# A change to a kernel

A Trainium2 kernel in raw Bass. Each change is traced through the code before it is run; then its result is given, and at the end why.

## The inputs

From the reference program:

~~~python
D_MODEL = 2048
BATCH = 1
SEQ = 256
DEPTH = 1
GRID_W = 64
CTX_LEN = 256
EPS = 1e-6
A_WIDTH = D_MODEL // 2
A_HEAD = 64
A_HEADS = A_WIDTH // A_HEAD
A_DECAY_RANK = 64
A_ICLR_RANK = 64
A_LN_EPS = 64e-5
B_WIDTH = D_MODEL // 2
B_HEADS = 4
B_KEY = B_WIDTH // 2
B_DK = B_KEY // B_HEADS
B_DV = B_WIDTH // B_HEADS
B_GATE_RANK = 16
B_GATE_NORM = 16.0
B_CHUNK = 64
IN_SIZES = (3 * A_WIDTH, A_WIDTH, 2 * A_DECAY_RANK, 2 * A_ICLR_RANK,
            B_KEY, B_KEY, B_WIDTH, B_WIDTH, 2 * B_GATE_RANK, D_MODEL, D_MODEL)
P_IN = 3 * A_WIDTH + A_WIDTH + 2 * A_DECAY_RANK + 2 * A_ICLR_RANK + 2 * B_KEY + 2 * B_WIDTH + 2 * B_GATE_RANK + 2 * D_MODEL
_first_inputs = first_inputs
_narrow_inputs = first_inputs
DEPTH_2 = 2
HEAD_DIM = 128
ROPE_THETA = 10000.0
NORM_EPS = 1e-6
A_HEADS_2 = 8
A_WIDTH_2 = A_HEADS_2 * HEAD_DIM
DIL_CONFIGS = ((128, 1), (512, 4), (2048, 16))
B_VDIM = 2 * HEAD_DIM
B_WIDTH_2 = B_HEADS * B_VDIM
Q_BLOCK = 128
C_HEADS = D_MODEL // HEAD_DIM
def setup_inputs(seed=0):
    out = dict(first_inputs(seed))
    for name, value in second_inputs(seed + 1).items():
        if name != "x":
            out[name + "_2"] = value
    return out
def setup_inputs(seed=0):
    import zlib
    import numpy as np
    out = dict(_drawn_inputs(seed))
    spreads = {}
    factors = {'norm_ab_2': 4.393, 'subln_ab_2': 8.0, 'norm_c_2': 8.0, 'final_norm_2': 2.84}
    for name, (base, spread) in spreads.items():
        noise = np.random.default_rng([zlib.crc32(name.encode()), seed]).standard_normal(out[name].shape)
        drawn = base * np.exp(spread * noise) if base else spread * noise
        out[name] = __import__('jax').numpy.asarray(drawn.astype(out[name].dtype))
    for name, factor in factors.items():
        out[name] = (out[name] * factor).astype(out[name].dtype)
    return out
~~~

## The kernel

This version passes the check below. Parts that the changes do not touch are left out, as marked.

~~~python
import itertools
import math
from contextlib import ExitStack
import concourse.bass as bass
from concourse import mybir
F32 = mybir.dt.float32
F32R = mybir.dt.float32r
ALU = mybir.AluOpType
ACT = mybir.ActivationFunctionType
AX = mybir.AxisListType
P = 128
T = 256
# ... lines 13 to 17 left out
C = 64
# ... lines 19 to 21 left out
GH = 4
# ... lines 23 to 30 left out
S_MERGE = S_GLA + U_GLA * GH
# ... lines 32 to 45 left out
for _name, _w in (("norm_g", KT), ("b_mod", 48), ("final_g", KT), ("norm_ab", KT), ("norm_c", KT),
                  ("final_norm", KT), ("b_norm_g", 2), ("subln", 2), ("gk_b", 8), ("lam", 4), ("cond", 32)):
    PV[_name] = slice(_n, _n + _w)
# ... lines 49 to 52 left out
CN = {}
_n = 0
for _name, _w in (("ident", P), ("mean", P), ("head", P), ("keep", 512), ("strict", 2 * C), ("incl", 2 * C),
                  ("one", 4 * C), ("merge", 4 * C), ("last", 2 * C), ("eye", C), ("gmask", 2 * P)):
    CN[_name] = slice(_n, _n + _w)
    _n += _w
NCN = _n
CN2 = {"cos": slice(0, 512), "sin": slice(512, 1024), "dil": slice(1024, 1024 + 384), "caus": slice(1408, 1408 + 384)}
NCN2 = 1408 + 384
def build(nc, stream, narrow, xT, par, pair_par, gk_w, consts, consts2, outT):
    ctx = ExitStack()
    with ctx:
# ... lines 65 to 81 left out
        ps = ctx.enter_context(nc.psum_tensor("ps", [P, 8, 512], F32))
# ... lines 83 to 86 left out
            def wait(self, eng, value):
                eng.wait_ge(self.sem, value + self.base)
# ... lines 89 to 136 left out
        def split_lo(pool, slot, s):
# ... lines 138 to 142 left out
            nc.gpsimd.tensor_tensor(wlo[slot], raw[slot], whi[slot].bitcast(F32), ALU.subtract).then_inc(lo_done, 1)
# ... lines 144 to 173 left out
        both = slice(0, 2)
# ... lines 175 to 190 left out
        W = work_stack.enter_context(nc.sbuf_tensor("W", [P, WORK], F32))
# ... lines 192 to 195 left out
        sq = W[:, 9728:9728 + 2048].rearrange("p (b s t) -> p b s t", b=4, s=2)
# ... lines 197 to 249 left out
        def sp_start(sp):
            for n in range(4):
                k = slice(n * KT // 4, (n + 1) * KT // 4)
# ... lines 253 to 287 left out
        def pe_norm(pe, k):
            pe.wait_ge(s_sqd if k % 2 else s_sqa, k // 2 + 1)
            j = k % 4
            nc.tensor.matmul(ps[32 * j:32 * j + 32, 7, :], meanw[:, 0:32], sq[:, j], start=k < 4, stop=k >= KT - 4)\
# ... lines 292 to 344 left out
        def dve_group_mod(dve, q):
            dve.wait_ge(s_turn, q + 1)
            bias = pv[:, PV["b_mod"]].unsqueeze(2).broadcast_to([P, 48, 2])
            rows = ps[:, 6, 0:4 * KT].rearrange("p (n c) -> p n c", c=2)
            g = pv[:, PV["norm_g"]].unsqueeze(2).broadcast_to([P, KT, 2])
            for half in range(2):
                n = slice(KT * half + GT * q, KT * half + GT * q + GT)
                nc.vector.tensor_tensor(mod_v[:, n, :], rows[:, n, :], bias[:, n, :], ALU.add).then_inc(s_mod, 1)
            dve.wait_ge(s_mod, 2 * q + 2)
            n, kk = slice(KT + GT * q, KT + GT * q + GT), slice(GT * q, GT * q + GT)
# ... lines 355 to 361 left out
        def dve_hl(dve, k):
            for s in range(2):
                dve.wait_ge(s_xn, 2 * k + s + 1)
                dve.wait_ge(s_hhi, 2 * k + s + 1)
                nc.vector.scalar_tensor_tensor(alo[:, s, k, :], xin[:, s, k, :], mod_v[:, k, s:s + 1],
                                               ahi[:, s, k, :].bitcast(F32), ALU.add, ALU.subtract).then_inc(s_hlo, 1)
# ... lines 368 to 370 left out
        def act_mod(act):
            for k in range(0, KT, 2):
# ... lines 373 to 376 left out
                nc.scalar.activation(sq[:, k % 4], xin[:, :, k, :], ACT.Square).then_inc(s_sqa, 1)
# ... lines 378 to 400 left out
        def dve_mod(dve):
            for k in range(1, KT, 2):
# ... lines 403 to 406 left out
                nc.vector.tensor_tensor(sq[:, k % 4], xin[:, :, k, :], xin[:, :, k, :], ALU.mult).then_inc(s_sqd, 1)
# ... lines 408 to 423 left out
        def pe_lora(pe, kt):
            half, k = kt // UK, kt % UK
            ends = dict(start=kt == 0, stop=False), dict(start=False, stop=kt == KT - 1)
# ... lines 427 to 430 left out
            cols = slice(NARROW * k, NARROW * k + P)
            nc.tensor.matmul(ps[:, 4, :], nhi[:, half, cols], ahi[:, :, kt, :], **ends[0])
            nc.tensor.matmul(ps[:, 4, :], nhi[:, half, cols], alo[:, :, kt, :], start=False, stop=False)
            ins = nc.tensor.matmul(ps[:, 4, :], nlo[:, half, cols], ahi[:, :, kt, :], **ends[1])
# ... lines 435 to 437 left out
            for t in range(2):
                out, slot = ps[:, 2 + t, :], 2 * half + t
                nc.tensor.matmul(out, whi[slot][:, k, :], ahi[:, :, kt, :], **ends[0])
                nc.tensor.matmul(out, whi[slot][:, k, :], alo[:, :, kt, :], start=False, stop=False)
                ins = nc.tensor.matmul(out, wlo[slot][:, k, :], ahi[:, :, kt, :], **ends[1])
# ... lines 443 to 453 left out
        def pool_narrow(pool, n):
            pool.wait_ge(nhi_done, n + 1)
            nc.gpsimd.tensor_tensor(nlo[:, n, 0:NW], nraw[n], nhi[:, n, 0:NW].bitcast(F32), ALU.subtract).then_inc(nlo_done, 1)
# ... lines 457 to 463 left out
        def area(cols):
            a = place[0]
            place[0] += cols
            assert place[0] <= WORK, place[0]
            return W[:, a:a + cols]
# ... lines 469 to 478 left out
        TA, CW = MB, YY
# ... lines 480 to 511 left out
        keep = cns[:, CN["keep"]]
        ORDER = ((4, 5, 6, 7, 0, 1, 2, 3), (7, 6, 5, 4, 3, 2, 1, 0))
        LEVELS = 5
        names = ("pst_in:16 hp:3 pad_k:2 pad_v:2 pad_r:1 conv_k:12 conv_v:12 conv_r:9 kk:1 kksq:1 "
                 "nrm_mm:1 lnn:1 rsn:1 kkn_ok:1 lora_mm:4 tw_ok:2 ta_ok:2 logw:1 cw:2 exps:2 ar_ok:4 dec_ok:3 "
                 "be1:1 be_ok:1 kd:1 kd2:1 ka_ok:1 rho_ok:1 bon1:1 bon_ok:1 zc:1 tz:1 z_ok:1 bonus_mm:1 bonp_ok:1 "
                 "prod_b:1 prod_a:1 prod_k:2 prod_q:2 ev_mb:2 ev_x1:2 ev_x:2 ev_mk:2 ev_q:2 "
                 "t_mm:10 xt_ev:10 y_mm:9 y_ev:9 x_mm:8 x_up:8 xtf_mm:1 xtf:2 "
                 "bt_mm:2 kt_mm:2 vt_mm:1 bt_ok:2 kt_ok:2 vt_ok:1 rhs_mm:8 rhs_ev:8 u_mm:8 u_ev:8 s_mm:7 st_ok:13 "
                 "kept:12 rho_mm:4 taken:7 out_mm:1 ys1:1 ys_ok:1 mean_mm:1 dev_ok:1 dsq:1 var_mm:1 lnv:1 rsv:1 y1:1 y2:1 pair_done:1 "
# ... lines 522 to 533 left out
        def side(n):
            return slice(C * n, C * n + C)
        def quarter(n, d):
            return slice(C * n + H * d, C * n + H * d + H)
        def cell(h, a, b=0):
            o = (h * 4 + a * 2 + b) * C
            return slice(o, o + C)
        def chunk(c):
            return slice(C * c, C * c + C)
        H = C // 2
        def cell_x(d, h, a, e):
            o = (((h * 2 + a) * 2 + d) * 2 + e) * C
            return slice(o, o + C)
# ... lines 547 to 608 left out
        def both_ways(q):
            for d in range(2):
                c = ORDER[d][q]
# ... lines 612 to 617 left out
        def pe_inverse(pe, i, feed):
# ... lines 619 to 687 left out
            def to_tokens(lv):
# ... lines 689 to 699 left out
                else:
                    R["ev_q"].wait(pe, i * 2 + 2)
                    R["conv_v"].wait(pe, i * 12 + 12)
                    turned(vc).then_inc(R["vt_mm"].sem, 1)
# ... lines 704 to 769 left out
        def pe_scan(pe, i, feed):
# ... lines 771 to 775 left out
            def taken_in(q):
                for d, h, tile, b, a, e, cols in both_ways(q):
                    ins = nc.tensor.matmul(ps[side(e), 2 + h, 0:C], MK[side(b), d, cell(h, a, e)], VT[side(b), tile, side(h)],
                                           start=True, stop=q == 0, skip_group_check=True)
                return ins
            fills = FILL if j < PAIRS else FILL_LAST
            R["vt_ok"].wait(pe, i + 1)
# ... lines 783 to 787 left out
            for q in range(8):
                old = ST[:, q % 2]
                if q:
                    R["taken"].wait(pe, i * 7 + q)
                    R["st_ok"].wait(pe, i * 13 + 2 * q - 1)
                    apart(pe)
                    for d, h, tile, b, a, e, cols in both_ways(q):
                        ins = nc.tensor.matmul(ps[side(e), 2 + h, 0:C], AL[side(h), d, cols], old[side(h), d],
                                               start=False, stop=True, skip_group_check=True)
# ... lines 797 to 808 left out
                if q >= 4:
                    for d, h, tile, b, a, e, cols in both_ways(q):
                        ins = nc.tensor.matmul(ps[side(h), 6 + d, cols], old[side(h), d], RHO[side(h), d, cols],
                                               start=q == 4, stop=False, skip_group_check=True)
                    ins.then_inc(R["rho_mm"].sem, 1)
                if q < 7:
                    for d, h, tile, b, a, e, cols in both_ways(q):
                        nc.tensor.matmul(ps[side(h), 4 + d, 0:C], KTK[side(b), d, tile, side(h)], VT[side(b), tile, side(h)],
                                         start=True, stop=False, skip_group_check=True)
# ... lines 818 to 823 left out
                if q < 7:
                    for d, h, tile, b, a, e, cols in both_ways(q):
                        ins = nc.tensor.matmul(ps[side(h), 4 + d, 0:C], BT[side(b), d, tile, side(h)], UU[side(b), side(h)],
                                               start=False, stop=True, skip_group_check=True)
                    ins.then_inc(R["s_mm"].sem, 1)
                    taken_in(q + 1).then_inc(R["taken"].sem, 1)
                if q >= 4:
                    R["rho_mm"].wait(pe, i * 4 + q - 3)
                    apart(pe)
                    for d, h, tile, b, a, e, cols in both_ways(q):
                        nc.tensor.matmul(ps[side(h), 6 + d, cols], VT[side(b), tile, side(h)], BKR5[side(b), h, 1, d, tile],
                                         start=False, stop=False, skip_group_check=True)
                        ins = nc.tensor.matmul(ps[side(h), 6 + d, cols], UU[side(b), side(h)], BKR5[side(b), h, 0, d, tile],
                                               start=False, stop=q == 7, skip_group_check=True)
# ... lines 838 to 929 left out
        def act_inverse(act, i):
# ... lines 931 to 942 left out
            R["z_ok"].wait(act, i)
# ... lines 944 to 982 left out
            nc.scalar.activation(zs, zt, ACT.Tanh, scale=0.5).then_inc(R["tz"].sem, 1)
            turned(5, 0)
            R["vt_mm"].wait(act, i + 1)
            nc.scalar.activation(VT, ps[:, 7, :].rearrange("p (c f) -> p c f", c=4), ACT.Copy).then_inc(R["vt_ok"].sem, 1)
            turned(5, 1)
        def act_scan(act, i):
# ... lines 989 to 995 left out
            def kept(q):
                R["st_ok"].wait(act, i * 13 + 2 * q - 1)
# ... lines 998 to 1077 left out
        def dve_lo(dve, j, n):
# ... lines 1079 to 1082 left out
            nc.vector.tensor_tensor(low, raw[s % RING], high.bitcast(F32), ALU.subtract).then_inc(lo_done, 1)
        def eight(v):
            return v.rearrange("p (c t) -> p c t", c=8)
        def bc8(mask):
            return mask.unsqueeze(1).broadcast_to([P, 8, C])
# ... lines 1088 to 1120 left out
        def dve_decay(dve, j):
# ... lines 1122 to 1125 left out
            nc.vector.tensor_tensor_scan(CW[:, 0, :], keep, TW[:, 0, :], 0.0, ALU.mult, ALU.add).then_inc(R["cw"].sem, 1)
            nc.vector.tensor_tensor_scan(CW[:, 1, ::-1], keep, TW[:, 1, ::-1], 0.0, ALU.mult, ALU.add)\
# ... lines 1128 to 1132 left out
        def dve_conv_v(dve, j):
            if j:
                R["vt_mm"].wait(dve, j)
# ... lines 1136 to 1140 left out
        def dve_key_lo(dve, j):
            R["ksh"].wait(dve, j + 1)
            nc.vector.tensor_tensor(key_lo, halves[j % 2], key_hi.bitcast(F32), ALU.subtract).then_inc(R["ksl"].sem, 1)
# ... lines 1144 to 1147 left out
        def dve_beta(dve, j):
# ... lines 1149 to 1152 left out
            nc.vector.scalar_tensor_tensor(BE, TA, 1.0, kkn.unsqueeze(1).broadcast_to([P, 2, 512]), ALU.add, ALU.mult)\
# ... lines 1154 to 1162 left out
        def dve_keyed_ways(dve, j):
            R["kd"].wait(dve, j + 1)
            nc.vector.tensor_tensor(TA, TA, kc.unsqueeze(1).broadcast_to([P, 2, 512]), ALU.mult).then_inc(R["kd2"].sem, 1)
# ... lines 1166 to 1169 left out
        def dve_alpha(dve, j):
# ... lines 1171 to 1174 left out
            for d in range(2):
                at, before = (slice(1, C), slice(0, C - 1)) if d == 0 else (slice(0, C - 1), slice(1, C))
                nc.vector.scalar_tensor_tensor(eight(AL[:, d, :])[:, :, at], eight(CW[:, d, :])[:, :, before], -1.0,
                                               k8[:, :, at], ALU.mult, ALU.mult).then_inc(R["ar_ok"].sem, 1)
                edge = slice(0, 1) if d == 0 else slice(C - 1, C)
                nc.vector.tensor_scalar(eight(AL[:, d, :])[:, :, edge], k8[:, :, edge], -1.0, None, ALU.mult)\
                    .then_inc(R["ar_ok"].sem, 1)
        def dve_rho(dve, j):
            DECS = decays[j % 2]
            R["conv_r"].wait(dve, j * 9 + 9)
            nc.vector.tensor_tensor(halves[j % 2].rearrange("p (d t) -> p d t", d=2), CW[:, :, 0:T],
                                    rc.unsqueeze(1).broadcast_to([P, 2, T]), ALU.mult).then_inc(R["rho_ok"].sem, 1)
            ends = eight(CW[:, 0, :])[:, :, C - 1]
            nc.vector.tensor_copy(DECS[:, 0:4, 0], ends[:, 4:8]).then_inc(R["dec_ok"].sem, 1)
            nc.vector.tensor_copy(DECS[:, 4:8, 0], ends[:, 0:4]).then_inc(R["dec_ok"].sem, 1)
# ... lines 1190 to 1206 left out
        def dve_gated(dve, i):
# ... lines 1208 to 1210 left out
            nc.vector.scalar_tensor_tensor(ydev, ydev, pp[:, PP["ln_g"]:PP["ln_g"] + 1], yrs, ALU.mult, ALU.mult)\
                .then_inc(R["y1"].sem, 1)
            R["y1"].wait(dve, i + 1)
# ... lines 1214 to 1217 left out
            R["z_ok"].wait(dve, i + 1)
# ... lines 1219 to 1222 left out
        def dve_inverse(dve, i, conv_v):
# ... lines 1224 to 1226 left out
            def one_head(h):
                return slice(2 * h * P, 2 * h * P + 2 * P)
            def masked(out, bank, h, mask, signal):
                nc.vector.tensor_tensor(out[:, :, one_head(h)].rearrange("p d (c t) -> p d c t", c=4),
                                        ps[:, bank, :].rearrange("p (d c t) -> p d c t", d=2, c=4),
                                        mask.unsqueeze(2).broadcast_to([P, 2, 4, C]), ALU.mult).then_inc(R[signal].sem, 1)
            def queried(h):
                R["prod_q"].wait(dve, i * 2 + h + 1)
                nc.vector.tensor_tensor(BKR[:, 512 * h:512 * h + 512].rearrange("p (d x t) -> p d x t", d=2, x=4),
                                        ps[:, 7, :].rearrange("p (d x t) -> p d x t", d=2, x=4),
                                        incl.unsqueeze(2).broadcast_to([P, 2, 4, C]), ALU.mult)\
# ... lines 1238 to 1243 left out
            if i:
                R["mh"].wait(dve, i)
                nc.vector.tensor_tensor(sum_lo, ysum, sum_hi.bitcast(F32), ALU.subtract).then_inc(R["ml"].sem, 1)
            R["prod_a"].wait(dve, i + 1)
            for h in range(2):
                nc.vector.tensor_tensor(X_heads[:, h], ps[:, 4 + h, :].rearrange("p (d a t) -> p d a t", d=2, a=2),
                                        one.unsqueeze(2).broadcast_to([P, 2, 2, P]), ALU.mult).then_inc(R["ev_x1"].sem, 1)
            R["ev_x1"].wait(dve, i * 2 + 2)
            for d in range(2):
                x = X_ways[:, d].rearrange("p c (e t) -> p c e t", e=2)
                nc.vector.tensor_tensor(x, x, eye.unsqueeze(1).unsqueeze(1).broadcast_to([P, 4, 2, C]), ALU.add)\
# ... lines 1255 to 1264 left out
            for lv in range(1, LEVELS):
                for d in range(2):
                    R["y_mm"].wait(dve, i * 9 + (lv - 1) * 2 + d + 1)
                    nc.vector.tensor_tensor(YY[:, d, 0:T].rearrange("p (b c t) -> p b c t", b=2, c=4),
                                            ps[:, 2 + 2 * d:4 + 2 * d, 0:P].rearrange("p b (c t) -> p b c t", c=4),
                                            merge[:, lv - 1, d].unsqueeze(1).unsqueeze(1).broadcast_to([P, 2, 4, H]),
                                            ALU.mult).then_inc(R["y_ev"].sem, 1)
                if lv == 1 and i:
                    R["vh"].wait(dve, i)
                    R["ysq"].wait(dve, i)
                    nc.vector.tensor_tensor(sum_lo, ytmp, sum_hi.bitcast(F32), ALU.subtract).then_inc(R["dsq"].sem, 1)
                if lv == 2 and i:
                    dve_gated(dve, i - 1)
                if lv == 3:
                    R["bh"].wait(dve, i + 1)
                    nc.vector.tensor_tensor(sum_lo, bon, sum_hi.bitcast(F32), ALU.subtract).then_inc(R["bl"].sem, 1)
# ... lines 1281 to 1295 left out
            R["tz"].wait(dve, i + 1)
            nc.vector.scalar_tensor_tensor(zs, zs, 1.0, zt, ALU.add, ALU.mult).then_inc(R["z_ok"].sem, 1)
# ... lines 1298 to 1304 left out
        def dve_scan(dve, i):
# ... lines 1306 to 1308 left out
            def state(q):
                R["s_mm"].wait(dve, i * 7 + q + 1)
                if q == 0:
                    nc.vector.tensor_tensor(ST[:, 1], ps[:, 4:6, 0:C],
                                            decays[i % 2][:, 0, :].unsqueeze(2).broadcast_to([P, 2, C]), ALU.mult)\
                        .then_inc(R["st_ok"].sem, 1)
                else:
                    R["kept"].wait(dve, i * 12 + 2 * q)
                    for d in range(2):
                        nc.vector.scalar_tensor_tensor(ST[:, (q + 1) % 2, d, :], ps[:, 4 + d, 0:C],
                                                       decays[i % 2][:, q, d:d + 1], SD[:, d, :], ALU.mult, ALU.add)\
                            .then_inc(R["st_ok"].sem, 1)
# ... lines 1321 to 1377 left out
            dve_scaled_keys(dve, 0)
            dve_bonus_in(dve, 0)
            conv_v = dve_conv_v(dve, 0)
            for i in range(PAIRS):
                dve_inverse(dve, i, conv_v)
                if i == PAIRS - 1:
                    dve_gate_weights(dve, 0)
                conv_v = dve_scan(dve, i)
        place[0] = 2048
        YB = area(KT // 2 * T).rearrange("p (k t) -> p k t", t=T)
        VF = area(1024)
        GL = area(1024).rearrange(dd, d=2)
        GE = area(1024).rearrange(dd, d=2)
        GC = area(1024).rearrange(dd, d=2)
        QD = area(512).rearrange(dd, d=2)
        KI = area(512).rearrange(dd, d=2)
        KS = area(1024).rearrange(dd, d=2)
        VTG = area(1024).rearrange("p (c f) -> p c f", c=4)
        KST = area(1024).rearrange("p (d c f) -> p d c f", d=2, c=4)
        AT = area(512).rearrange("p (d c t) -> p d c t", d=2, c=2)
        SG = area(1024).rearrange("p (b d v) -> p b d v", b=2, d=2)
        zg = area(512)
# ... lines 1400 to 1410 stand in the diff
                     (s_rstd, 1), (s_lcp, 3), (s_pads, 1), (s_masks, 16)))
        free.extend((handle, U_MOD // DEEP * 16) for handle in mraw_in)
        free.extend((handle, 16) for handle in s_x + nraw_in)
        retire(R)
        G = counts("g", names, GH)
        y16 = W[:, 0:KT * T].rearrange("p (k t) -> p k t", k=KT)
        Y_PARTS = (slice(0, 4), slice(4, 8), slice(8, 12), slice(12, 14), slice(14, 16))
        def q_held(i):
            return ps[:, 4, T:] if i else ps[:, 0, 0:T]
        def z_held(i, n):
            return ps[:, 0, T:] if i == 0 and n == 0 else ps[:, 4, T * n:T * n + T]
        def y_high(act, n):
            k = Y_PARTS[n]
            nc.scalar.activation(ahi[:, 1, k, :], y16[:, k, :], ACT.Copy).then_inc(M["yhi"].sem, 1)
        def y_low(dve, n):
            k = Y_PARTS[n]
            M["yhi"].wait(dve, n + 1)
            nc.vector.tensor_tensor(alo[:, 1, k, :], y16[:, k, :], ahi[:, 1, k, :].bitcast(F32), ALU.subtract)\
                .then_inc(M["ylo"].sem, 1)
        def pe_gates(pe, i):
            G["gw_ok"].wait(pe, 2 * i + 2)
            for d in range(2):
# ... lines 1433 to 1437 left out
                    next(feed)
            fill(4)
            R["ys1"].wait(pe, PAIRS)
            pe_gates(pe, 0)
            R["ys_ok"].wait(pe, PAIRS)
            nc.tensor.matmul(ps[:, 3, 0:T], headw, ysum, start=True, stop=True).then_inc(R["mean_mm"].sem, 1)
            fill(4)
            R["dsq"].wait(pe, PAIRS)
            nc.tensor.matmul(ps[:, 3, T:], headw, ytmp, start=True, stop=True).then_inc(R["var_mm"].sem, 1)
            for _ in feed:
                pass
            R["lnv"].wait(pe, PAIRS)
        def pe_gla(pe, feed):
            for i in range(GH):
                def tile(k, out, sel):
                    mm_tile(pe, S_GLA, i, U_GLA, k, out, sel)
                def next_v(u):
                    s = S_GLA + (i + 1) * U_GLA + u
                    mm_unit(pe, s % RING, s, ps[:, 1, :], both, UK * u, u == 0, u == 1)
                if i == 0:
                    pe_gla_first(pe, feed)
                else:
# ... lines 1460 to 1466 stand in the diff
                G["qd_ok"].wait(pe, i + 1)
                G["ki_ok"].wait(pe, i + 1)
                if i:
                    G["lns"].wait(pe, i)
                for d in range(2):
                    for c in range(2):
                        t = slice(P * c, P * c + P)
                        ins = nc.tensor.matmul(ps[:, 7, (2 * d + c) * P:(2 * d + c) * P + P], KI[:, d, t], QD[:, d, t],
                                               start=True, stop=True)
                ins.then_inc(G["att_mm"].sem, 1)
                tile(10, ps[:, 4, T:], 0)
                G["vf_ok"].wait(pe, 2 * i + 2)
                G["gl1"].wait(pe, 2 * i + 2)
                for c in range(4):
                    for m in range(2):
                        o = (c % 2) * T + m * P
                        ins = nc.tensor.transpose(ps[:, 5 + c // 2, o:o + P], VF[:, m * 512 + c * P:m * 512 + c * P + P],
                                                  ident)
                ins.then_inc(G["vt_mm"].sem, 1)
                G["ks_ok"].wait(pe, i + 1)
                for d in range(2):
                    for c in range(4):
                        ins = nc.tensor.transpose(ps[:, 2 + d, c * P:c * P + P], KS[:, d, c * P:c * P + P], ident)
                ins.then_inc(G["kst_mm"].sem, 1)
                if i + 1 < GH:
                    next_v(0)
                G["at_ok"].wait(pe, 2 * i + 2)
                G["vt_ok"].wait(pe, i + 1)
                if i:
                    G["head_done"].wait(pe, i)
                else:
                    G["z_ok"].wait(pe, 2)
                for m in range(2):
                    for d in range(2):
                        for c in range(2):
                            o = m * T + P * c
# ... lines 1503 to 1532 stand in the diff
                G["sq"].wait(pe, i + 1)
                for m in range(2):
                    ins = nc.tensor.matmul(ps[:, 7, 0:T], meanw, sqg[:, m * T:m * T + T], start=m == 0, stop=m == 1)
                ins.then_inc(G["ms_mm"].sem, 1)
        def act_gla(act):
            for i in range(GH):
                def hi(*ks):
                    for k in ks:
                        s = S_GLA + i * U_GLA + k
                        split_hi(act, s % RING, s)
                def values(n):
                    act.wait_ge(unit_used, S_GLA + i * U_GLA + (2, 10)[n])
                    if i:
                        G["vt_mm"].wait(act, i)
                    nc.scalar.activation(VF[:, 512 * n:512 * n + 512], ps[:, (1, 3)[n], :], ACT.Copy).then_inc(G["vf_ok"].sem, 1)
                if i == 0:
                    act_ysum(act, PAIRS - 1)
                values(0)
                if i:
                    hi(6, 7, 8)
                hi(9)
# ... lines 1554 to 1568 left out
                nc.scalar.activation(QD, GC[:, :, 0:T], ACT.Exp, scale=1.0 / 16).then_inc(G["eq"].sem, 1)
                nc.scalar.activation(KI, GC[:, :, 0:T], ACT.Exp, scale=-1.0 / 16).then_inc(G["ekn"].sem, 1)
                for d in range(2):
                    end = GC[:, d, (C - 1 if d == 0 else 0)::C]
# ... lines 1573 to 1578 left out
                if i == GH - 1:
# ... lines 1580 to 1582 left out
                if i == GH - 1:
                    G["head_done"].wait(act, GH - 1)
                    G["const"].wait(act, 2 + GH - 1)
# ... lines 1586 to 1588 left out
                for n in range(2):
                    nc.scalar.activation(zg[:, T * n:T * n + T], z_held(i, n), ACT.Tanh, scale=0.5).then_inc(G["tz"].sem, 1)
                if i + 1 < GH:
                    hi(15)
                G["vt_mm"].wait(act, i + 1)
                nc.scalar.activation(VTG.rearrange("p c f -> p (c f)"), ps[:, 5:7, :].rearrange("p b n -> p (b n)"),
                                     ACT.Copy).then_inc(G["vt_ok"].sem, 1)
                G["kst_mm"].wait(act, i + 1)
                nc.scalar.activation(KST.rearrange("p d c f -> p (d c f)"), ps[:, 2:4, :].rearrange("p b n -> p (b n)"),
                                     ACT.Copy).then_inc(G["kst_ok"].sem, 1)
                if i + 1 < GH:
                    hi(16)
                G["o_mm"].wait(act, i + 1)
                nc.scalar.activation(sqg, ps[:, 0, :], ACT.Square).then_inc(G["sq"].sem, 1)
                if i + 1 < GH:
                    hi(17)
                G["ms_mm"].wait(act, i + 1)
                nc.scalar.activation(rsg, ps[:, 7, 0:T], ACT.Ln, bias=kst_[:, 3:4], scale=KT * P / 256.0)\
                    .then_inc(G["lns"].sem, 1)
                G["lns"].wait(act, i + 1)
                nc.scalar.activation(rsg, rsg, ACT.Exp, scale=-0.5).then_inc(G["rs"].sem, 1)
        def pool_gla(pool):
            with pool.Fori(0, GH) as i:
                for k in range(U_GLA):
                    split_lo(pool, (S_GLA + k + LEAD) % RING, (i, U_GLA, S_GLA + k + LEAD))
        def dve_gate_weights(dve, i):
# ... lines 1615 to 1620 left out
            nc.vector.tensor_copy(gkw[0:32, :].rearrange("p (d n) -> p d n", d=2), gw4[0:32, :, P * i:P * i + P])\
                .then_inc(G["gw_ok"].sem, 1)
            nc.vector.tensor_copy(gbias[:, 0:2].unsqueeze(2), gk_b[:, :, i:i + 1]).then_inc(G["gw_ok"].sem, 1)
        def dve_gla(dve):
            nc.vector.memset(kst_[:, 3:4], EPS).then_inc(G["const"].sem, 1)
            nc.vector.tensor_scalar(small[:, 68:70], pv[:, PV["b_norm_g"]], 0.5, None, ALU.mult).then_inc(G["const"].sem, 1)
            dve_ysum(dve, PAIRS - 1)
            dve_ydev(dve, PAIRS - 1, 3)
            G["const"].wait(dve, 2)
            for i in range(GH):
                G["gw_ok"].wait(dve, 2 * i + 2)
                G["gabs"].wait(dve, 2 * i + 2)
                for d in range(2):
                    nc.vector.tensor_scalar(GL[:, d, :], ps[:, 5 + d, :], gbias[:, d:d + 1], 0.0, ALU.add, ALU.min)\
                        .then_inc(G["gl1"].sem, 1)
                G["gl1"].wait(dve, 2 * i + 2)
                G["gln"].wait(dve, i + 1)
                nc.vector.tensor_tensor(GL, GL, GE, ALU.subtract).then_inc(G["gl2"].sem, 1)
                G["gl2"].wait(dve, i + 1)
                nc.vector.tensor_tensor_scan(GC[:, 0, :], keep, GL[:, 0, :], 0.0, ALU.mult, ALU.add)\
                    .then_inc(G["gc"].sem, 1)
                nc.vector.tensor_tensor_scan(GC[:, 1, ::-1], keep, GL[:, 1, ::-1], 0.0, ALU.mult, ALU.add)\
# ... lines 1643 to 1652 stand in the diff
                G["eq"].wait(dve, i + 1)
                dve.wait_ge(unit_used, i * U_GLA + (S_GLA + 4))
                nc.vector.scalar_tensor_tensor(QD, QD, P ** -0.5, q_held(i).unsqueeze(1).broadcast_to([P, 2, T]),
                                               ALU.mult, ALU.mult).then_inc(G["qd_ok"].sem, 1)
                G["ekn"].wait(dve, i + 1)
                dve.wait_ge(unit_used, i * U_GLA + (S_GLA + 8))
                nc.vector.tensor_tensor(KI, KI, ps[:, 2, 0:T].unsqueeze(1).broadcast_to([P, 2, T]), ALU.mult)\
                    .then_inc(G["ki_ok"].sem, 1)
                G["eks"].wait(dve, i + 1)
                nc.vector.tensor_tensor(KS, KS, ps[:, 2, :].unsqueeze(1).broadcast_to([P, 2, 512]), ALU.mult)\
                    .then_inc(G["ks_ok"].sem, 1)
                if i == GH - 1:
                    y_low(dve, 0)
                    y_low(dve, 1)
                G["att_mm"].wait(dve, i + 1)
                for d in range(2):
                    nc.vector.scalar_tensor_tensor(AT[:, d], ps[:, 7, d * T:d * T + T].rearrange("p (c t) -> p c t", c=2),
                                                   3e38, gmask[:, d].unsqueeze(1).broadcast_to([P, 2, P]), ALU.min,
                                                   ALU.mult).then_inc(G["at_ok"].sem, 1)
                if i == GH - 1:
                    y_low(dve, 2)
                    y_low(dve, 3)
                G["tz"].wait(dve, 2 * i + 2)
                for n in range(2):
                    z = zg[:, T * n:T * n + T]
                    nc.vector.scalar_tensor_tensor(z, z, 1.0, z_held(i, n), ALU.add, ALU.mult).then_inc(G["z_ok"].sem, 1)
# ... lines 1679 to 1696 stand in the diff
                G["z_ok"].wait(dve, 2 * i + 2)
                for m in range(2):
                    nc.vector.tensor_tensor(sqg[:, m * T:m * T + T], ps[:, 0, m * T:m * T + T], rsg, ALU.mult)\
                        .then_inc(G["y1"].sem, 1)
                G["y1"].wait(dve, 2 * i + 2)
                for m in range(2):
                    nc.vector.scalar_tensor_tensor(YB[:, 2 * i + m, :], sqg[:, m * T:m * T + T], small[:, 68 + m:69 + m],
                                                   zg[:, m * T:m * T + T], ALU.mult, ALU.mult)\
                        .then_inc(G["head_done" if m else "const"].sem, 1)
        M = counts("m", "yhi ylo x_in c_in tg m1 m2 mix mhi mlo xr gate_in0 gate_in1 gate_acc gate_mm gate_ok", 1)
        retire(G)
        def act_ysplit(act):
            split_hi(act, (S_MERGE + LEAD) % RING, S_MERGE + LEAD)
            G["head_done"].wait(act, GH)
            G["const"].wait(act, 2 + GH)
            y_high(act, 4)
            split_hi(act, (S_MERGE + 1 + LEAD) % RING, S_MERGE + 1 + LEAD)
        def dve_ysplit(dve):
            y_low(dve, 4)
        work_stack.close()
        XR = ctx.enter_context(nc.sbuf_tensor("XR", [P, KT, T], F32))
        cns2 = sb("cns2", NCN2)
        V = ctx.enter_context(nc.sbuf_tensor("V", [P, 5648], F32))
        mix_stack = ExitStack()
        mhl = mix_stack.enter_context(nc.sbuf_tensor("mhl", [P, 2, KT, T], F32R))
        mhi, mlo = mhl[:, 0], mhl[:, 1]
        graw = [mix_stack.enter_context(nc.sbuf_tensor(f"graw{u}", [P, UK * P], F32)).ap()
                .rearrange("p (k n) -> p k n", k=UK) for u in range(2)]
        vplace = [0]
        def varea(cols):
            a = vplace[0]
            vplace[0] += cols
            assert vplace[0] <= 5648, vplace[0]
            return V[:, a:a + cols]
        tg = varea(1024).rearrange("p (b n) -> p b n", b=2)
        mx = varea(512).rearrange("p (b n) -> p b n", b=2)
        assert M["mix"].base > 1
        def pe_merge(pe):
            G["z_ok"].wait(pe, 2 * GH)
            G["st_ok"].wait(pe, GH * 14)
            with pe.Fori(0, KT // 2) as i:
                for n in range(2):
                    M["mix"].wait(pe, i * 2 + n - 1)
                    b = S_MERGE + U_MERGE * n
                    bank = 4 - 4 * n
                    if n:
                        G["head_done"].wait(pe, GH)
                    mm_tile(pe, b, i, 12, 0, ps[:, bank, 0:T], 0)
                    mm_tile(pe, b, i, 12, 2, ps[:, bank + 1, 0:T], 0)
                    M["gate_ok"].wait(pe, i * 2 + n)
                    for u in range(2):
                        M["ylo"].wait(pe, (2, 5)[u])
                        mm_unit(pe, (b + 4 + u) % RING, i * 12 + (b + 4 + u), ps[:, bank + 2 + u, 0:T], 1, UK * u, True,
                                True)
                    M["gate_acc"].wait(pe, (i * 2 + n + 1) * KT)
                    nc.tensor.matmul(ps[:, 6 - bank, T:T + 1], gacc, kst_[:, 2:3], start=True, stop=True)\
                        .then_inc(M["gate_mm"].sem, 1)
        def act_merge(act):
            with act.Fori(0, KT // 2) as i:
                def hi(*ks):
                    for k in ks:
                        split_hi(act, (S_MERGE + k + LEAD) % RING, (i, 12, S_MERGE + k + LEAD))
                for n in range(2):
                    k = U_MERGE * n
                    bank = 4 - 4 * n
# ... lines 1762 to 1778 left out
        def sp_merge(sp):
            with sp.Fori(0, KT // 2) as i:
                for r in range(2 * U_MERGE):
# ... lines 1782 to 1784 left out
                    if r6 in (2, 3):
                        u = r6 - 2
                        R["pair_done"].wait(sp, PAIRS)
                        G["gl1"].wait(sp, 2 * GH)
# ... lines 1789 to 1798 left out
        def dve_merge(dve):
            with dve.Fori(0, KT // 2) as i:
                for n in range(2):
# ... lines 1802 to 1825 left out
                    nc.vector.tensor_tensor(mlo[:, nsl, :].rearrange("p a t -> p (a t)"), mx[:, n, :],
                                            mhi[:, nsl, :].rearrange("p a t -> p (a t)").bitcast(F32), ALU.subtract)\
# ... lines 1828 to 1834 left out
        def out_phase(name, base, gate, hl, ready, gain, width, split, act_then):
            N = S[name] = counts(name, "done half sq hhi hlo acc accs mm a1 a2 root r tab" + (" x" if base == S_OUT3 else ""), 1)
# ... lines 1837 to 1855 left out
            def act_(act):
                def hi(i, k):
                    split_hi(act, (base + k + LEAD) % RING, (i, RING, base + k + LEAD))
                def tile(i, n):
# ... lines 1860 to 1868 left out
                    if width > T:
                        nc.scalar.activation(sqv[:, n, T:], x, ACT.Square, scale=pv[:, PV["final_g"]][:, g:g + 1])\
                            .then_inc(N["sq"].sem, 2)
                        ins.then_inc(N["sq"].sem, 1)
                    else:
                        ins.then_inc(N["sq"].sem, 3)
                    if not split:
                        N["sq"].wait(act, 3 * g + 3)
# ... lines 1877 to 1898 left out
            def dve_(dve):
                nc.vector.memset(ps[:, 7, 0:width], 0.0).then_inc(N["acc"].sem, 1)
                def pair(i, last=False):
                    for n in range(2):
# ... lines 1903 to 1916 left out
                        if split:
                            done.wait(dve, i * 2 + n + 1)
                            N["hhi"].wait(dve, i * 2 + n + 1)
                            nc.vector.scalar_tensor_tensor(alo[:, 0, gsl, :].rearrange("p a t -> p (a t)"), x, gain[:, gsl],
                                                           ahi[:, 0, gsl, :].rearrange("p a t -> p (a t)").bitcast(F32),
                                                           ALU.mult, ALU.subtract).then_inc(N["hlo"].sem, 1)
                        if last and n:
                            break
                        N["sq"].wait(dve, i * 6 + 3 * n + 3)
# ... lines 1926 to 1962 left out
        def pe_sums(pe, name, width):
# ... lines 1964 to 1966 left out
            N["sq"].wait(pe, 3 * KT)
# ... lines 1968 to 1981 left out
        def dve_tables(dve, name, part):
# ... lines 1983 to 1986 left out
            s2 = held.unsqueeze(1).broadcast_to([P, 2, T])
# ... lines 1988 to 2011 left out
        def dve_after_out1(dve):
            dve_scales(dve, "out1", 2 * T)
            dve_tables(dve, "out1", slice(T, 2 * T))
        def dve_lam(dve):
            L["lex"].wait(dve, 1)
            nc.vector.tensor_tensor(lamv[:, 4:5], lamv[:, 3:4], lamv[:, 2:3], ALU.subtract).then_inc(L["d"].sem, 1)
# ... lines 2018 to 2025 left out
        def dve_after_out2(dve):
            dve_scales(dve, "out2", T)
            dve_tables(dve, "out2", slice(0, T))
# ... lines 2029 to 2037 left out
        def dve_final(dve):
# ... lines 2039 to 2041 left out
            for k in range(4, KT, 4):
                nc.vector.tensor_tensor(XR[:, k:k + 4, :], XR[:, k:k + 4, :],
                                        ps[:, 7, 0:T].unsqueeze(1).broadcast_to([P, 4, T]), ALU.mult).then_inc(N["x"].sem, 1)
        def pool_final(pool):
# ... lines 2046 to 2048 left out
            nc.gpsimd.tensor_tensor(XR[:, 0:4, :], XR[:, 0:4, :], sr[:, T:2 * T].unsqueeze(1).broadcast_to([P, 4, T]),
# ... lines 2050 to 2052 left out
        def head_phase(name, base, heads, maskname, y0, out, ready, scale, pe_between, residual):
            A = counts(name, ("copy:4 part:4 rot:4 t2:2 t1:2 qk:2 s_mm sm mx nm p rc pn pt_mm pt_ok vf vt_mm vt_ok o_mm zs tz "
                                                 "zz y yhi done xr"), heads)
            mask = cns2[:, CN2[maskname]]
            def pe_(pe):
# ... lines 2058 to 2061 left out
                def body(i, more):
# ... lines 2063 to 2073 left out
                    ins.then_inc(A["vt_mm"].sem, 1)
# ... lines 2075 to 2080 left out
                    A["vt_ok"].wait(pe, i + 1)
                    A["pt_ok"].wait(pe, i + 1)
                    nc.tensor.matmul(ps[:, 6, 0:T], vt[:, 0, :], pt[:, 0:T], start=True, stop=False)
                    nc.tensor.matmul(ps[:, 6, P:T], vt[:, 1, :], pt[:, T:], start=False, stop=True)\
                        .then_inc(A["o_mm"].sem, 1)
# ... lines 2086 to 2095 left out
            def act_(act):
                with act.Fori(0, heads) as i:
# ... lines 2098 to 2121 left out
                    A["vt_mm"].wait(act, i + 1)
                    nc.scalar.activation(vt.rearrange("p c f -> p (c f)"), ps[:, 5, 0:T], ACT.Copy).then_inc(A["vt_ok"].sem, 1)
# ... lines 2124 to 2126 left out
                    nc.scalar.activation(ztan, zz, ACT.Tanh, scale=0.5).then_inc(A["tz"].sem, 1)
# ... lines 2128 to 2132 left out
            def dve_(dve):
                def body(i, first=False):
                    if not first:
                        A["done"].wait(dve, i)
                    for b in range(2):
                        half = slice(T * b, T * b + T)
# ... lines 2139 to 2179 left out
                    A["tz"].wait(dve, i + 1)
                    nc.vector.scalar_tensor_tensor(zz, ztan, 1.0, zz, ALU.add, ALU.mult).then_inc(A["zz"].sem, 1)
                    A["zz"].wait(dve, i + 1)
                    A["o_mm"].wait(dve, i + 1)
# ... lines 2184 to 2187 left out
                    nc.vector.tensor_tensor(alo[:, 1, nsl, :].rearrange("p a t -> p (a t)"), yv,
                                            ahi[:, 1, nsl, :].rearrange("p a t -> p (a t)").bitcast(F32), ALU.subtract)\
# ... lines 2190 to 2204 left out
        def diff_phase(name, base, heads, y0, scale):
            names = ("copy:8 part:8 rot:8 t2:4 t1:4 qk:4 s_mm:2 sm:2 mx:4 nm:4 p:4 rc:1 rl:1 pn:4 pd:2 pt_mm:1 pt_ok:1 vf:1 vt_mm:1 "
                     "vt_ok:1 o_mm:1 zs:1 tz:1 zz:1 sq:1 ms_mm:1 lns:1 rs:1 y1:1 y2:2 yhi:1 done:1")
            B = counts(name, names, heads)
            mask = cns2[:, CN2["caus"]]
            s2 = scale.unsqueeze(1).broadcast_to([P, 2, T])
            def halves2(v):
                return v.rearrange("p (m t) -> p m t", m=2)
            def pe_(pe):
                def unit(i, k, k0):
                    mm_wide(pe, (base + k) % RING, i * U_DIFF + (base + k), 0, acts[:, :, 0], k0, k0 == 0, k0 > 0)
                def body(i, more):
# ... lines 2217 to 2239 left out
                    ins.then_inc(B["vt_mm"].sem, 1)
# ... lines 2241 to 2246 left out
                    B["vt_ok"].wait(pe, i + 1)
# ... lines 2248 to 2253 left out
                    ins.then_inc(B["o_mm"].sem, 1)
                    if more:
                        unit(i, U_DIFF, 0)
                    B["sq"].wait(pe, i + 1)
                    for m in range(2):
                        ins = nc.tensor.matmul(ps[:, 5, 0:T], meanw, yv2[:, m * T:m * T + T], start=m == 0, stop=m == 1)
                    ins.then_inc(B["ms_mm"].sem, 1)
# ... lines 2261 to 2267 left out
            def act_(act):
                with act.Fori(0, heads) as i:
# ... lines 2270 to 2304 left out
                    B["vt_mm"].wait(act, i + 1)
                    nc.scalar.activation(vt2.rearrange("p c f -> p (c f)"), ps[:, 7, :], ACT.Copy)\
                        .then_inc(B["vt_ok"].sem, 1)
# ... lines 2308 to 2314 left out
                    nc.scalar.activation(zt2, zz2, ACT.Tanh, scale=0.5).then_inc(B["tz"].sem, 1)
                    B["o_mm"].wait(act, i + 1)
                    nc.scalar.activation(yv2, ps[:, 4, :], ACT.Square).then_inc(B["sq"].sem, 1)
                    hi(16)
                    B["ms_mm"].wait(act, i + 1)
                    nc.scalar.activation(rs2, ps[:, 5, 0:T], ACT.Ln, bias=kst_[:, 3:4], scale=KT * P / 256.0)\
                        .then_inc(B["lns"].sem, 1)
                    B["lns"].wait(act, i + 1)
                    nc.scalar.activation(rs2, rs2, ACT.Exp, scale=-0.5).then_inc(B["rs"].sem, 1)
# ... lines 2324 to 2328 left out
            def dve_(dve):
                with dve.Fori(0, heads) as i:
                    B["done"].wait(dve, i)
                    for n in range(4):
                        half = slice(n % 2 * T, n % 2 * T + T)
# ... lines 2334 to 2379 left out
                    B["tz"].wait(dve, i + 1)
                    nc.vector.scalar_tensor_tensor(zz2, zt2, 1.0, zz2, ALU.add, ALU.mult).then_inc(B["zz"].sem, 1)
                    B["rs"].wait(dve, i + 1)
                    nc.vector.tensor_tensor(halves2(yv2), halves2(ps[:, 4, :]),
                                            rs2.unsqueeze(1).broadcast_to([P, 2, T]), ALU.mult).then_inc(B["y1"].sem, 1)
                    B["y1"].wait(dve, i + 1)
                    B["zz"].wait(dve, i + 1)
                    for m in range(2):
                        half = slice(m * T, m * T + T)
# ... lines 2389 to 2393 left out
                    nc.vector.tensor_tensor(alo[:, 1, nsl, :].rearrange("p a t -> p (a t)"), yv2,
                                            ahi[:, 1, nsl, :].rearrange("p a t -> p (a t)").bitcast(F32), ALU.subtract)\
# ... lines 2396 to 2492 left out
def _shape_constants():
# ... lines 2494 to 2500 left out
    cn[:, CN["keep"]] = (tok % C != 0).reshape(1, -1)
# ... lines 2502 to 2534 left out
def kernel(x, c, ctx, c_ctx, w_mod, b_mod, norm_g, w_in, conv_w, a_w0, a_w2, a_a0, a_a2, a_k_k, a_k_a,
# ... lines 2536 to 2555 left out
    v_b, z_b = (units(wi[:, a:a + 1024]).reshape(GH, 2, 2, P, UK * P) for a in (5376, 6400))
# ... lines 2557 to 2602 left out
~~~

## The check

Each version is built for the chip and then run in the instruction-level simulator with its race detector on. The run must end, and the outputs must be finite and agree with the reference within bounds. A version can fail by a data race, a semaphore race, a deadlock, NaN or inf, wrong values, a read of memory that it has not written, or a refusal by the build. The simulator fills memory that was never written with NaN and refuses most reads of bytes that still belong to an earlier tile. The race detector takes semaphore waits and drains, with what follows from them, as order. Queue order serves between TensorE's matmuls and transposes, except in the row-tile case below; on another engine it does not order a compute instruction's write after an earlier compute instruction's read, whatever the distance. It also counts as data races, when nothing orders them, two engines on one PSUM bank and 32-partition quadrant, reads included; two matmuls from different row tiles of one tiling mode into one bank and quadrant; and two Pool instructions in which different Q7 cores both read or both write the same 16 partitions, the cores being counted from each operand's start partition. A wait on an engine's compute instruction covers its earlier compute instructions. Most reads of SBUF or PSUM bytes last written under another tensor's name are refused, padding included.

## Change 1, to the kernel above

~~~diff
--- before.py
+++ after.py
@@ -1400,11 +1400,12 @@
         sqg = area(512)
         rsg = area(256)
         DEC = area(16).rearrange("p (d c) -> p d c", d=2)
+        SUF = area(16).rearrange("p (d c) -> p d c", d=2)
         gkw_all, gkw, gbias = kck, pad0[:, 0:256], pad0[:, 256:260]
         gmask = cns[:, CN["gmask"]].rearrange("p (d t) -> p d t", d=2)
         names = ("gw_in=16 gw_ok:2 gk_mm:2 vf_ok:2 gabs:2 gexp:1 gln:1 gl1:2 gl2:1 gc:2 dif:2 eq:1 ekn:1 eks:1 dec:2 "
-                 "qd_ok:1 ki_ok:1 ks_ok:1 att_mm:1 at_ok:2 vt_mm:1 vt_ok:1 kst_mm:1 kst_ok:1 ds_mm:7 "
-                 "st_ok:14 o_step:3 o_mm:1 tz:2 z_ok:2 sq:1 ms_mm:1 lns:1 rs:1 y1:2 head_done:1 const=6")
+                 "qd_ok:1 ki_ok:1 ks_ok:1 att_mm:1 at_ok:2 vt_mm:1 vt_ok:1 kst_mm:1 kst_ok:1 ds_mm:4 "
+                 "suf:4 st_ok:8 o_step:3 o_mm:1 tz:2 z_ok:2 sq:1 ms_mm:1 lns:1 rs:1 y1:2 head_done:1 const=6")
         free.extend(((mod_used, U_MOD), (s_sqa, KT // 2), (s_sqd, KT // 2), (s_sqmm, KT), (s_xn, 2 * KT),
                      (s_hhi, 2 * KT), (s_hlo, 2 * KT), (s_turn, GROUPS), (s_row, GROUPS), (s_mod, 2 * GROUPS), (s_gm, GROUPS), (s_par, 16), (s_cns, 16),
                      (nhi_done, 2), (nlo_done, 2), (narrow_used, 1), (s_silu, 1), (s_cond, 3), (s_ms, 2), (s_part, 1), (s_comb, 1), (s_root, 1),
@@ -1460,7 +1461,7 @@
                     G["z_ok"].wait(pe, 2 * i)
                     tile(2, q_held(i), 0)
                     tile(4, ps[:, 4, 0:T], 0)
-                    G["st_ok"].wait(pe, 14 * i)
+                    G["st_ok"].wait(pe, 8 * i)
                     pe_gates(pe, i)
                     tile(6, ps[:, 2, :], both)
                 tile(8, ps[:, 3, :], both)
@@ -1503,30 +1504,35 @@
                             nc.tensor.matmul(ps[:, 0, o:o + P], VTG[:, c, m * P:m * P + P], AT[:, d, c],
                                              start=m == 0 and d == 0 and c == 0, stop=False, skip_group_check=True)
                 G["kst_ok"].wait(pe, i + 1)
+                def context():
+                    for d in range(2):
+                        for c in range(2, 4):
+                            ins = nc.tensor.matmul(ps[:, 5 + d, 0:T], KST[:, d, c], VTG[:, c, :], start=c == 2, stop=c == 3)
+                    ins.then_inc(G["ds_mm"].sem, 1)
                 def addition(q):
-                    if q >= 2:
-                        G["st_ok"].wait(pe, i * 14 + 2 * q - 2)
+                    if q >= 5:
+                        G["st_ok"].wait(pe, i * 8 + 2 * (q - 4))
                     for d in range(2):
                         c = ORDER[d][q]
                         tk = slice(C * (c % 2), C * (c % 2) + C)
                         ins = nc.tensor.matmul(ps[:, (2, 5)[q % 2] + d, 0:T], KST[tk, d, c // 2], VTG[tk, c // 2, :],
                                                start=True, stop=True)
                     ins.then_inc(G["ds_mm"].sem, 1)
-                addition(0)
-                for q in range(8):
+                context()
+                addition(4)
+                for q in range(4, 8):
                     if q < 6:
                         addition(q + 1)
-                    if q >= 4:
-                        G["st_ok"].wait(pe, i * 14 + 2 * q)
-                        for d in range(2):
-                            c = ORDER[d][q]
-                            for m in range(2):
-                                o = m * T + C * c
-                                ins = nc.tensor.matmul(ps[:, 0, o:o + C], SG[:, q % 2, d, m * P:m * P + P],
-                                                       QD[:, d, C * c:C * c + C], start=False, stop=q == 7 and d == 1,
-                                                       skip_group_check=True)
-                        if q < 7:
-                            ins.then_inc(G["o_step"].sem, 1)
+                    G["st_ok"].wait(pe, i * 8 + 2 * (q - 3))
+                    for d in range(2):
+                        c = ORDER[d][q]
+                        for m in range(2):
+                            o = m * T + C * c
+                            ins = nc.tensor.matmul(ps[:, 0, o:o + C], SG[:, q % 2, d, m * P:m * P + P],
+                                                   QD[:, d, C * c:C * c + C], start=False, stop=q == 7 and d == 1,
+                                                   skip_group_check=True)
+                    if q < 7:
+                        ins.then_inc(G["o_step"].sem, 1)
                 ins.then_inc(G["o_mm"].sem, 1)
                 if i + 1 < GH:
                     next_v(1)
@@ -1643,10 +1649,16 @@
                     .then_inc(G["gc"].sem, 1)
                 G["gc"].wait(dve, 2 * i + 2)
                 for d in range(2):
-                    g3 = GC[:, d, :].rearrange("p (c t) -> p c t", t=C)
-                    e = C - 1 if d == 0 else 0
+                    ends = GC[:, d, (C - 1 if d == 0 else 0)::C]
+                    nc.vector.tensor_copy(SUF[:, d, 0:4], ends[:, 0:4]).then_inc(G["suf"].sem, 1)
+                    after = slice(None, 3, -1) if d == 0 else slice(4, None)
+                    nc.vector.tensor_tensor_scan(SUF[:, d, after], keep[:, 1:5], ends[:, after], 0.0, ALU.mult, ALU.add)\
+                        .then_inc(G["suf"].sem, 1)
+                for d in range(2):
+                    G["suf"].wait(dve, 4 * i + 2 * d + 2)
                     nc.vector.tensor_tensor(KS[:, d, :].rearrange("p (c t) -> p c t", t=C),
-                                            g3[:, :, e:e + 1].broadcast_to([P, 8, C]), g3, ALU.subtract)\
+                                            SUF[:, d, :].unsqueeze(2).broadcast_to([P, 8, C]),
+                                            GC[:, d, :].rearrange("p (c t) -> p c t", t=C), ALU.subtract)\
                         .then_inc(G["dif"].sem, 1)
                 if i == 0:
                     dve_gated(dve, PAIRS - 1)
@@ -1679,18 +1691,18 @@
                 if i + 1 < GH:
                     dve_gate_weights(dve, i + 1)
                 G["dec"].wait(dve, 2 * i + 2)
-                for q in range(7):
-                    G["ds_mm"].wait(dve, i * 7 + q + 1)
+                for q in range(3, 7):
+                    G["ds_mm"].wait(dve, i * 4 + q - 2)
                     if q >= 5:
                         G["o_step"].wait(dve, i * 3 + q - 4)
                     for d in range(2):
                         c = ORDER[d][q]
                         new = SG[:, (q + 1) % 2, d, :]
                         add = ps[:, (2, 5)[q % 2] + d, 0:T]
-                        if q == 0:
+                        if q == 3:
                             nc.vector.tensor_copy(new, add).then_inc(G["st_ok"].sem, 1)
                         else:
-                            G["st_ok"].wait(dve, i * 14 + 2 * (q - 1) + d + 1)
+                            G["st_ok"].wait(dve, i * 8 + 2 * (q - 4) + d + 1)
                             nc.vector.scalar_tensor_tensor(new, SG[:, q % 2, d, :], DEC[:, d, c:c + 1], add,
                                                            ALU.mult, ALU.add).then_inc(G["st_ok"].sem, 1)
                 G["rs"].wait(dve, i + 1)
~~~

### Trace

1. The diff, in its own order:
   - Areas: `SUF = area(16)` is added after `DEC`, viewed as [P, 2, 8].
   - Names: `ds_mm:7` becomes `ds_mm:4`, `suf:4` is new, and `st_ok:14` becomes `st_ok:8`.
   - `pe_gla`, before `pe_gates(pe, i)`: the wait on `st_ok` goes from `14 * i` to `8 * i`.
   - `pe_gla`, end of a head: `context()` writes banks 5 and 6. `addition` runs for q = 4, 5, 6 on banks 2/3 and 5/6, and the output matmuls run for q = 4..7 on bank 0.
   - `dve_gla`: two copies and two scans fill `SUF`, and `KS` becomes `SUF` minus `GC`.
   - `dve_gla` state loop: q runs 3..6, with new numbers on `ds_mm` and `st_ok`.

2. Space and names. From `place[0] = 2048`, the areas end as follows: YB 4096, VF 5120, GL 6144, GE 7168, GC 8192, QD 8704, KI 9216, KS 10240, VTG 11264, KST 12288, AT 12800, SG 13824, zg 14336, sqg 14848, rsg 15104, DEC 15120, SUF 15136. The growth is 64 bytes per partition. The value of `WORK` and the earlier phase's use of columns 15120..15135 are in left-out lines, so neither can be decided here. `SUF` belongs to tensor `W`. Columns 0:4 come from the copy and 4:8 from the scan, so all eight are written before they are read.

3. Is the suffix sum right for d = 0? The context order is 4, 5, 6, 7. `after = slice(None, 3, -1)` visits 7, 6, 5, 4. `keep[:, 1:5]` holds tokens 1..4, all 1 because `tok % C != 0`. So SUF[7] = e7, SUF[6] = e7+e6, and SUF[4] = e7+e6+e5+e4. Chunk 4 must decay to its own end and then through 5, 6 and 7, which is that sum. For d = 1 the order is 7, 6, 5, 4 and `slice(4, None)` gives SUF[4] = e4 up to SUF[7] = e4+e5+e6+e7, again right. Chunks 0..3 keep their own ends, as before. Every exponent SUF − GC adds only non-positive decays, so the exp cannot overflow.

4. Ordering around `SUF`. The writes follow `G["gc"].wait(dve, 2 * i + 2)`. The reads wait for `4 * i + 2 * d + 2`: at i = 0 these are 2 and 4, after each direction's copy and scan, and at i = 3 they are 14 and 16. Can the next head's write meet the previous head's read? DVE waits for `eks` of head i before it scales `KS`. That exp transforms the differences, and the `dif` count is still 2 per head. The ACT wait on `dif` is in a left-out line, but the exp's data dependence on `KS` already needs it in the passing code. Operands are fp32 in SBUF, with all 128 partitions starting at 0, so they are legal for VectorE.

5. `context()` is traced by matmul. `KST[:, d, c]` for c = 2, 3 is 128 tokens by 128 keys, covering chunks 4/5 and then 6/7. `VTG[:, c, :]` is 128 by 256. The output `ps[:, 5 + d, 0:T]` takes `start` at c = 2 and `stop` at c = 3. Each direction has its own bank, so one group's `first_mm` cannot clear the other's bits; the Trainium skill's PSUM page puts that clearing at bank times quadrants. Banks 5 and 6 held the V transposes, and `vt_ok` was waited on before. Banks 2 and 3 held the K transposes, and `kst_ok` covers `addition(4)`.

6. `ds_mm` counts: context gives 1, `addition(4)` gives 2, `addition(5)` at q = 4 gives 3, and `addition(6)` at q = 5 gives 4. The condition `q < 6` stops there. DVE waits for `4i + q - 2`, which is 1, 2, 3, 4 for q = 3..6. The bank pairs (2,5)[q % 2] are 5, 2, 5, 2, which match context, 4, 5 and 6.

7. `st_ok` inside a head. DVE posts 2 for each q = 3..6, totalling 8. `addition(5)` waits for 8i+2 (the q = 3 copies have left banks 5/6) and `addition(6)` waits for 8i+4. Output steps 4, 5, 6, 7 wait for 2, 4, 6, 8. At q = 3 DVE writes slot 0, and PE reads slot 0 at q = 4. At q = 6 it writes slot 1, and PE reads slot 1 at q = 7. DVE's own waits at q = 4 are 8i+1 and 8i+2, and at q = 6 they are 8i+5 and 8i+6, each being the preceding state of that direction.

8. `SG` reuse. The write to slot 0 at q = 5 waits for `o_step` 3i+1, after PE's q = 4 read. The write to slot 1 at q = 6 waits for 3i+2. Across heads, the q = 3 and q = 4 writes come after the DVE wait on `rs` of the earlier head, and that chain goes through `o_mm`, after the q = 7 matmuls. The chain is complete.

9. Next head's gate banks: `G["st_ok"].wait(pe, 8 * i)` at i = 1 needs 8, which is exactly head 0's total, so banks 5/6 are free for `pe_gates`. This one was renumbered in the diff.

10. Is every consumer of the renumbered semaphores changed? For `ds_mm`, the printed consumer is the DVE loop, and it is changed. For `st_ok`, `pe_merge` opens with `G["z_ok"].wait(pe, 2 * GH)` and then `G["st_ok"].wait(pe, GH * 14)`. No hunk touches this line. With `GH = 4` it asks for 56 above the base. The increments after the change are 4 heads × 4 steps × 2 directions = 32 above the base. The wait method is `eng.wait_ge(self.sem, value + self.base)`, with no clipping.

11. Could something else lift that semaphore by 24 more? `retire(G)` comes after `M = counts(...)`, so the merge counters do not take G's handles. Later phases such as `out_phase` may take them. Their DVE work stands behind `dve_merge`, whose gate and mix work depends on `pe_merge` matmuls: PE itself waits for `gate_acc` and `mix` inside that loop and has not entered it. ACT's and DVE's merge loops need the values in banks that only those matmuls fill. Nothing before them posts to G's `st_ok` again. PE stands at 32 against 56 for ever.

12. Weighing. The suffix algebra, the banks and the per-head counts agree. The uncertain items are the `WORK` limit and the old occupants of 16 columns, both unseen. The certain fault is the stale end-of-phase count in `pe_merge`, met on every schedule once the four heads finish. The forecast is a hang at that wait, with the other engines then stalled behind PE.

Verdict before the run: it deadlocks (chance of passing: 3 in 100).

### Result

The version deadlocked.

~~~text
DeadlockException: Deadlock detected!
simulate(): machine quiescent with 6 timeline(s) still parked — deadlock:
  Core 0: PE waits for DVE, DVE waits for ACT, ACT waits for PE.
  The program has branches, so an instruction said to be still to come may never run.
  Core 0: PE is stuck at I-18058 (RegisterMove, just after kernel.py:1541): mraw_in0 (Sem137) is 160 and must be >= 184. DVE I-7061 (Reciprocal, kernel.py:2176) would add 1, but comes 357 instructions after I-20954, where DVE is stuck; 1 more instruction would add to it.
  Core 0: DVE is stuck at I-20954 (FusedRegOps, just before kernel.py:1828): r_pad_k (Sem149) is 17 and must be >= 19. ACT I-2807 (Activation, kernel.py:1776) would add 1, but comes 5 instructions after I-2791, where ACT is stuck; 7 more instructions would add to it.
  Core 0: ACT is stuck at I-2791 (Activation, kernel.py:136): unit_used (Sem107) is 116 and must be >= 117. PE I-18095 (Matmult, kernel.py:151) would add 1, but comes 27 instructions after I-18058, where PE is stuck; 123 more instructions would add to it.
  Core 0: SP is stuck at I-20898 (FusedRegOps, just before kernel.py:115): lo_done (Sem106) is 120 and must be >= 121. PL I-890 (TensorTensor, kernel.py:143) adds 1 on each pass of its loop, and PL is stuck in that loop at I-895; 24 more instructions would add to it.
  Core 0: PL is stuck at I-895 (RegisterAlu, just before kernel.py:143): hi_done (Sem105) is 120 and must be >= 121. ACT I-2791 (Activation, kernel.py:136) would add 1, but ACT is stuck at it; 135 more instructions would add to it.
~~~

## Trying a fix

Step 10 found this fault. The PE line of the message shows its semaphore, printed under its first name `mraw_in0`, at 160 against 184. The gap of 24 is the 56 that `GH * 14` asks for less the 32 posted, so the base is 128. No other printed wait keeps the old count.

~~~diff
--- before.py
+++ after.py
@@ -1746,5 +1746,5 @@
         def pe_merge(pe):
             G["z_ok"].wait(pe, 2 * GH)
-            G["st_ok"].wait(pe, GH * 14)
+            G["st_ok"].wait(pe, GH * 8)
             with pe.Fori(0, KT // 2) as i:
                 for n in range(2):
~~~

The wait becomes 32 above the base, exactly what four heads post, and still holds PE until the last state step has read its banks. PE then enters the merge loop, which frees ACT, DVE, Pool and SP in turn. No space or new count is added. Remaining risks are a race over the 16 columns of `SUF` with an earlier phase, or a stale count in a left-out line. Both look small, since the run built and reached the merge. Chance of passing: 90 in 100.

The patched version passed the check.

The pass confirms that the stale total was the only fault the check could meet, and that the columns of `SUF`, which the forecast feared, raise none there; the patched version was not run on a chip. The patch cures the fault, gives up no overlap and undoes no part of the change. The mended wait itself holds PE back no further: PE has already waited for the same 32 before the output matmuls of the last head at q = 7. That the semaphore printed as `mraw_in0` is `st_ok` on a reused handle with base 128 is likely: the lines that hand out handles are left out.

## Why change 1 failed

A wait for at least a count can pass only if that many increments come before it. Before the change each head posted 14, so `GH * 14` was the exact total and the wait passed once the last state had left its banks. A chip would hang too: the Trainium skill's page on debugging hangs names an unsatisfiable semaphore wait as a cause (not run on a chip).

The trace in hindsight. The forecast was right, and step 10 decided it. Step 11 rightly ruled out later increments. The recount of steps 5 to 9 holds: `ds_mm` 1 to 4, `st_ok` 2 to 8 per head, `8 * i` at the gates. Step 2 left the `WORK` limit and the earlier occupants of the columns of `SUF` open, and step 4 left the ACT wait on `dif` to an unseen line; the patched version, which keeps all of this, settles them for the check.

To carry over. When a change alters how many increments a loop posts per trip, recompute every wait on that semaphore, including the end-of-phase total in the next phase's function, where no hunk may reach.
